# A change to a kernel

A Trainium2 kernel in Tile. Each change is traced through the code before it is run; then its result is given, and at the end why.

## The inputs

From the reference program:

~~~python
D_MODEL = 1024
BATCH = 1
SEQ = 512
DEPTH = 1
N_META = 16
BLOCK = 128
WINDOW = 128
ATTN_PAD = BLOCK - N_META
ATTN_WIDTH = D_MODEL // 2
HEAD_DIM = 64
N_Q_HEADS = ATTN_WIDTH // HEAD_DIM
N_KV_HEADS = 2
GQA = N_Q_HEADS // N_KV_HEADS
KV_WIDTH = N_KV_HEADS * HEAD_DIM
SSM_WIDTH = D_MODEL - ATTN_WIDTH
SSM_CH = 16
SSM_GROUPS = SSM_WIDTH // SSM_CH
SSM_STATE = 64
DT_MIN = 0.001
DT_MAX = 0.1
IN_WIDTH = ATTN_WIDTH + 2 * KV_WIDTH + SSM_WIDTH
PEER_HEADS = 8
PEER_N_KEYS = 128
PEER_EXPERTS = PEER_N_KEYS * PEER_N_KEYS
PEER_TOPK = 16
PEER_DK = 256
PEER_HALF = PEER_DK // 2
PEER_CHUNK = 256
NORM_EPS = 1e-6
MASK_VALUE = -1e30
kernel_name = "hymba_swa_s5_peer_block"
~~~

The reference program's inputs, by name, type and shape:

~~~text
x: float32 [1, 512, 1024]
meta_tokens: float32 [16, 1024]
norm1_g: float32 [1, 1024]
w_in: float32 [1, 1024, 1280]
q_norm_g: float32 [1, 64]
k_norm_g: float32 [1, 64]
attn_sinks: float32 [1, 8]
ssm_a_re: float32 [1, 32, 64]
ssm_a_im: float32 [1, 32, 64]
ssm_log_dt: float32 [1, 32]
ssm_b_re: float32 [1, 32, 64, 16]
ssm_b_im: float32 [1, 32, 64, 16]
ssm_c_re: float32 [1, 32, 16, 64]
ssm_c_im: float32 [1, 32, 16, 64]
ssm_d: float32 [1, 512]
ssm_glu_w: float32 [1, 512, 512]
ssm_glu_b: float32 [1, 512]
attn_out_g: float32 [1, 512]
ssm_out_g: float32 [1, 512]
w_out: float32 [1, 1024, 1024]
norm2_g: float32 [1, 1024]
peer_w_query: float32 [1, 1024, 2048]
peer_sub_keys: float32 [1, 8, 2, 128, 128]
peer_u: float32 [1, 16384, 1024]
peer_v: float32 [1, 16384, 1024]
~~~

## The kernel

This version passes the check below. Parts that the changes do not touch are left out, as marked.

~~~python
import contextlib
import numpy as np
import concourse.bass as bass
from concourse import mybir
F32 = mybir.dt.float32
F32R = mybir.dt.float32r
F16 = mybir.dt.float16
I32 = mybir.dt.int32
U32 = mybir.dt.uint32
AF = mybir.ActivationFunctionType
ALU = mybir.AluOpType
AX = mybir.AxisListType
PSUM = bass.MemoryType.PSUM
D = 1024
T = 512
NB = 4
KD = 8
META = 16
EPS = 1e-6
NEG = -1e30
PERM = [0, 4, 1, 5, 2, 6, 3, 7]
APERM = [0, 1, 4, 5, 2, 3, 6, 7]
PI = 3.141592653589793
MAGIC = 12582912.0
def consts():
    i = np.arange(128)
    ident = np.eye(128, dtype=np.float32)
    own = np.where(i[None, :] <= i[:, None], 0.0, NEG).astype(np.float32)
    prev = np.where(i[None, :] > i[:, None], 0.0, NEG).astype(np.float32)
    rep = np.zeros((128, 128), np.float32)
    rep[i % 16, i] = 1.0
    col = np.arange(512)
    bd = ((i[:, None] // 16) == (col[None, :] // 64)).astype(np.float32)
    id16 = np.zeros((128, 16), np.float32)
    id16[i, i % 16] = 1.0
    return dict(consts=np.concatenate([ident, prev, own, rep, bd], 1)), id16
def pack(I):
    A = {k: np.asarray(v)[0] if k != "meta_tokens" else np.asarray(v) for k, v in I.items()}
    c = np.ascontiguousarray
    P = {}
# ... lines 41 to 52 left out
    st = lambda m: c(m.reshape(16, 2, 64).transpose(1, 2, 0).reshape(128, 16))
# ... lines 54 to 80 left out
    return P
def split(nc, hi, lo, src, scale=None):
    if scale is None:
        nc.scalar.copy(hi, src)
        nc.vector.tensor_tensor(lo, src, hi.bitcast(F32), op=ALU.subtract)
    else:
        nc.scalar.activation(hi, src, AF.Copy, scale=scale)
        nc.vector.scalar_tensor_tensor(lo, src, scale, hi.bitcast(F32), op0=ALU.mult, op1=ALU.subtract)
def rsqrt(nc, pool, out, x, n, scale, eps, name, parts=128):
    m = pool.tile([128, n], F32, name=name + "_m", tag="rs_m")[:parts]
    y = pool.tile([128, n], F32, name=name + "_y", tag="rs_y")[:parts]
    t = pool.tile([128, n], F32, name=name + "_t", tag="rs_t")[:parts]
    nc.vector.tensor_scalar(m, x, scale, eps, op0=ALU.mult, op1=ALU.add)
    nc.scalar.activation(y, m, AF.Ln)
    nc.scalar.activation(y, y, AF.Exp, scale=-0.5)
    nc.vector.tensor_tensor(t, y, y, op=ALU.mult)
    nc.vector.scalar_tensor_tensor(t, t, -0.5, m, op0=ALU.mult, op1=ALU.mult)
    nc.vector.scalar_tensor_tensor(out, t, 1.5, y, op0=ALU.add, op1=ALU.mult)
SL = 576
def front(tc, I, bounce, hcd, ident, cst, sl):
    nc = tc.nc
    V, S, E, G = nc.vector, nc.scalar, nc.tensor, nc.sync
    with contextlib.ExitStack() as ctx:
        P0 = ctx.enter_context(tc.tile_pool(name="f0", bufs=1))
        TM = ctx.enter_context(tc.tile_pool(name="ftm", bufs=3))
        PA = ctx.enter_context(tc.tile_pool(name="pA", bufs=4, space=PSUM))
        PB = ctx.enter_context(tc.tile_pool(name="pB", bufs=4, space=PSUM))
        mid = ctx.enter_context(contextlib.ExitStack())
        SP = mid.enter_context(tc.tile_pool(name="fS", bufs=1))
        def shaped(t, shape):
            n = int(np.prod(shape[1:]))
            ax = " ".join("abcd"[:len(shape) - 1])
            return t[:shape[0], :n].rearrange("p (%s) -> p %s" % (ax, ax),
                                              **{"abcd"[i]: shape[1 + i] for i in range(1, len(shape) - 1)})
        def b8(name, shape):
            return shaped(SP.tile([128, 2112], F32, name=name, tag="b8", bufs=5), shape)
        def big(name):
            return SP.tile([128, 4096], F32, name=name, tag="big", bufs=2)
        def pb(name):
            return PB.tile([128, 512], F32, name=name, tag="pb")
        def pa(name):
            return PA.tile([128, 512], F32, name=name, tag="pa")
        def small(name, shape=(128, 16)):
            return P0.tile(list(shape), F32, name=name)
        def tt(o, a, b, op):
            V.tensor_tensor(o, a, b, op=op)
        def cmul(or_, oi, ar, ai, br, bi, t1, t2, conj=False):
            tt(t1, ar, br, ALU.mult)
            tt(t2, ai, bi, ALU.mult)
            tt(or_, t1, t2, ALU.add if conj else ALU.subtract)
            tt(t1, ai, br, ALU.mult)
            tt(t2, ar, bi, ALU.mult)
            tt(oi, t1, t2, ALU.subtract if conj else ALU.add)
        pk = P0.tile([128, 110], F32, name="pk")
# ... lines 135 to 139 left out
        ones = P0.tile([128, 128], F32, name="ones")
        V.memset(ones, 1.0)
        xh, xl, kvw, wq, wu = [], [], [], [], []
        def load_x(k):
            raw = sl(f"xr{k}")
            G.dma_start(raw[:, :META + T], I["xT"][:, k])
            xh.append(sl(f"xh{k}", F32R)[:, :META + T])
            xl.append(sl(f"xl{k}", F32R)[:, :META + T])
            split(nc, xh[k], xl[k], raw[:, :META + T])
        def load_w(nm, k, into):
            raw = sl(f"{nm}r{k}")
            G.dma_start(raw[:, :512], I[nm][:, k])
# ... lines 152 to 158 left out
            else:
                split(nc, hi, lo, raw[:, :512], g1[:, k:k + 1])
                into.append((hi, lo))
        def prod3(o, lh, ll, rh, rl, first, last):
            E.matmul(o, lh, rh, start=first, stop=False)
            E.matmul(o, lh, rl, start=False, stop=False)
            E.matmul(o, ll, rh, start=False, stop=last)
# ... lines 166 to 175 left out
        ss = P0.tile([128, 10], F32, name="ss1")
# ... lines 177 to 185 left out
        r1 = P0.tile([128, 5], F32, name="r1")
        rsqrt(nc, TM, r1, ss[:, 0:5], 5, 1.0 / D, EPS, "r1")
        v_sb = P0.tile([128, NB, 128], F32, name="v_sb")
        k_sb = P0.tile([128, 5, 128], F32, name="k_sb")
        vm = P0.tile([128, 128], F32, name="vm")
# ... lines 191 to 205 left out
        for n in range(NB):
            dg = TM.tile([128, 128], F32, name="dg", tag="dg")
            V.tensor_scalar(dg, ident, r1[:, n:n + 1], None, op0=ALU.mult)
            E.matmul(ps_r[:, n * 128:(n + 1) * 128], ones, dg, start=True, stop=True)
        dg = TM.tile([128, 128], F32, name="dg", tag="dg")
# ... lines 211 to 242 left out
        V.tensor_scalar(kk, kk, MAGIC, None, op0=ALU.subtract)
        c1 = 6.28125
        c2 = float(np.float32(2 * PI - c1))
# ... lines 246 to 277 left out
        bcp = P0.tile([128, 4, 16, 16], F32, name="bcp")
# ... lines 279 to 284 left out
        WT = big("WT").rearrange("p (g r n) -> p g r n", g=16, r=2)
# ... lines 286 to 313 left out
        EE = b8("EE", [128, 2, 16, 66])
        er, ei = EE[:, 0], EE[:, 1]
        TE = b8("TE", [128, 2, 16, 66])
# ... lines 317 to 361 left out
        SS = b8("SS", [128, 2, 16, 66])
        sr, si = SS[:, 0], SS[:, 1]
        for (ga, gb) in ((0, 6), (6, 11), (11, 16)):
# ... lines 365 to 384 left out
        for q4 in range(4):
            p = pb("ps_y")
            for gi in range(4):
                g = q4 * 4 + gi
                for g2 in range(2):
# ... lines 390 to 394 left out
                    E.matmul(o, si[ks, g, 1:65], vi[q4][ks, gi, 1:9].rearrange("p j q -> p (j q)"), start=False,
                             stop=True)
            S.activation(z[:, :, q4 * 4:q4 * 4 + 4].rearrange("p j g q -> p g j q"),
                         p.rearrange("p (g j q) -> p g j q", g=4, j=8), AF.Gelu)
# ... lines 399 to 402 left out
        for gb in range(2):
            for jq in range(2):
                p = pb("ps_zt")
                for jj in range(4):
                    j = jq * 4 + jj
                    E.transpose(p[:, jj * 128:jj * 128 + 128], z[:, j, gb * 8:gb * 8 + 8].rearrange("p g q -> p (g q)"),
                                ident)
                for g2 in range(2):
                    S.copy(zT[:, 2 * gb + g2].rearrange("p (c j) -> p j c", j=8)[:, jq * 4:jq * 4 + 4],
                           p.rearrange("p (j g c) -> p j g c", j=4, g=2)[:, :, g2])
        hb = small("hb", (128, 4))
        V.tensor_scalar(hb, glu_b, 0.5, None, op0=ALU.mult)
        mh = [sl(f"mh{k}", F32R)[:, :T] for k in range(KD)]
        ml = [sl(f"ml{k}", F32R)[:, :T] for k in range(KD)]
        for t in range(4):
# ... lines 418 to 420 left out
            sg = sl("sg")[:, :512]
            S.activation(sg, p, AF.Tanh, bias=hb[:, t:t + 1], scale=0.5)
            V.scalar_tensor_tensor(z2[:, t], sg, 1.0, zT[:, t], op0=ALU.add, op1=ALU.mult)
            split(nc, mh[4 + t], ml[4 + t], z2[:, t])
        p_ss = pb("ps_ss")
        for t in range(4):
            S.activation(zT[:, t], z2[:, t], AF.Square)
        for n in range(NB):
            for t in range(4):
                E.matmul(p_ss[:, n:n + 1], zT[:, t, n * 128:n * 128 + 128], ones[:, 0:1], start=(t == 0), stop=(t == 3))
# ... lines 431 to 434 left out
        V.tensor_scalar(r_s, r_s, 0.5, None, op0=ALU.mult)
        kT = P0.tile([128, T], F32, name="kT")
        kTm = P0.tile([128, META], F32, name="kTm")
        vbd = P0.tile([128, 512], F32, name="vbd")
        kq = small("kq", (128, 1))
        tt(kq, qg, kg, ALU.mult)
        V.tensor_scalar(kq, kq, 0.125, None, op0=ALU.mult)
        def head_norm(name, x, nh, parts=128):
            sq = sl(name + "sq")[:parts, :nh * 64]
            S.activation(sq, x, AF.Square)
            ms = TM.tile([128, 10], F32, name="hms", tag="hms")[:parts, :nh]
            V.tensor_reduce(ms, sq.rearrange("p (h d) -> p h d", d=64), axis=AX.X, op=ALU.add)
            o = TM.tile([128, 10], F32, name="hsc", tag="hsc")[:parts, :nh]
            rsqrt(nc, TM, o, ms, nh, 1.0 / 64, EPS, name, parts)
            x3 = x.rearrange("p (h d) -> p h d", d=64)
            V.tensor_tensor(x3, x3, o[:, :, None].to_broadcast([parts, nh, 64]), op=ALU.mult)
        head_norm("hk", k_sb[:, 0:4].rearrange("p n d -> p (n d)"), 8)
        head_norm("hm", k_sb[:META, 4], 2, META)
        p = pb("ps_kt")
        for n in range(NB):
            E.transpose(p[:, n * 128:n * 128 + 128], k_sb[:, n], ident)
        S.activation(kT, p, AF.Copy, scale=kq)
        p = pb("ps_mt")
        E.transpose(p[:, :META], k_sb[:META, 4], ident[:META, :META])
        S.activation(kTm, p[:, :META], AF.Copy, scale=kq)
        E.matmul(p[:, 128:256], rep[:META], vm[:META], start=True, stop=True)
        for a in range(2):
            cs = slice(256 * a, 256 * a + 256)
            V.tensor_tensor(vbd[:, cs].rearrange("p (v i d) -> p v i d", v=2, i=2),
                            p[:, 128:256].rearrange("p (v d) -> p v d", v=2)[:, :, None].to_broadcast([128, 2, 2, 64]),
                            bdm[:, cs].rearrange("p (v i d) -> p v i d", v=2, i=2), op=ALU.mult)
        ssa = small("ssa", (128, 4))
        for n in range(NB):
            head_norm("hq", q_sb[n], 8)
            p = pb("ps_qt")
            for i in range(4):
                E.transpose(p[:, i * 128:i * 128 + 128], q_sb[n][:, i * 128:i * 128 + 128], ident)
            qT = shaped(sl("qT"), [128, 4, 128])
            S.copy(qT, p.rearrange("p (i t) -> p i t", i=4))
            w0 = 1 if n == 0 else 0
            lo = 128 * w0
            k0 = (n - 1) * 128 + lo
            s = [shaped(sl("sc"), [128, 2, 272]) for i in range(4)]
            mx = TM.tile([128, 8], F32, name="mx", tag="mx")
            pm = [pb("ps_sm0"), pb("ps_sm1")]
            for a in range(2):
                p = [pb("ps_s0"), pb("ps_s1")]
                for ii in range(2):
                    i = 2 * a + ii
                    for kv in range(2):
                        ks = slice(64 * kv, 64 * kv + 64)
                        E.matmul(p[kv][:, 256 * ii + lo:256 * ii + 256], qT[ks, i], kT[ks, k0:n * 128 + 128],
                                 start=True, stop=True)
                    for kv in range(2):
                        ks = slice(64 * kv, 64 * kv + 64)
                        E.matmul(pm[kv][:, i * 16:i * 16 + 16], qT[ks, i], kTm[ks], start=True, stop=True)
                for kv in range(2):
                    V.tensor_tensor(s[2 * a + kv][:, :, lo:256], p[kv].rearrange("p (v k) -> p v k", v=2)[:, :, lo:],
                                    mask[:, None, lo:].to_broadcast([128, 2, 256 - lo]), op=ALU.add)
            for i in range(4):
                S.copy(s[i][:, :, 256:],
                       pm[i % 2][:, (i // 2) * 32:(i // 2) * 32 + 32].rearrange("p (h m) -> p h m", m=16))
                V.tensor_reduce(mx[:, 2 * i:2 * i + 2], s[i][:, :, lo:], axis=AX.X, op=ALU.max)
            tt(mx, mx, sinks, ALU.max)
            es = TM.tile([128, 8], F32, name="es", tag="es")
            tt(es, sinks, mx, ALU.subtract)
            S.activation(es, es, AF.Exp)
            V.tensor_scalar(mx, mx, -1.0, None, op0=ALU.mult)
            sm = TM.tile([128, 8], F32, name="sm", tag="sm")
            for h in range(8):
                e = s[h // 2][:, h % 2, lo:]
                S.activation(e, e, AF.Exp, bias=mx[:, h:h + 1], accum_out=sm[:, h:h + 1])
            tt(sm, sm, es, ALU.add)
            V.reciprocal(sm, sm)
            smt = TM.tile([128, 128], F32, name="smt", tag="smt")
            for i in range(4):
                V.tensor_copy(smt[:, 32 * i:32 * i + 32].rearrange("p (h m) -> p h m", m=16), s[i][:, :, 256:])
            p = pb("ps_ptm")
            E.transpose(p[:, :128], smt, ident)
            pTm = TM.tile([128, 128], F32, name="pTm", tag="pTm")
            S.copy(pTm, p[:, :128])
            po = pa("ps_o")
            E.matmul(po, pTm, vbd, start=True, stop=False)
            for i in range(4):
                p = pb("ps_pt")
                pv = p.rearrange("p (v w q) -> p v w q", v=2, w=2)
                pT = shaped(sl("pT"), [128, 2, 2, 128])
                for h in range(2):
                    for w in range(w0, 2):
                        E.transpose(pv[:, h, w], s[i][:, h, w * 128:w * 128 + 128], ident)
                (S.copy if i % 2 else V.tensor_copy)(pT[:, :, w0:], pv[:, :, w0:])
                vs = slice(64 * (i % 2), 64 * (i % 2) + 64)
                for h in range(2):
                    o = po[:, (2 * i + h) * 64:(2 * i + h) * 64 + 64]
                    for w in range(w0, 2):
                        E.matmul(o, pT[:, h, w], v_sb[:, n - 1 + w, vs], start=False,
                                 stop=(i == 3 and h == 1 and w == 1))
            at = sl("at")[:, :512]
            V.tensor_tensor(at.rearrange("p (h d) -> p h d", d=64), po.rearrange("p (h d) -> p h d", d=64),
                            sm[:, :, None].to_broadcast([128, 8, 64]), op=ALU.mult)
            sq = sl("asq")[:, :512]
            S.activation(sq, at, AF.Square, accum_out=ssa[:, n:n + 1])
            p = pb("ps_at")
            for i in range(4):
                E.transpose(p[:, i * 128:i * 128 + 128], at[:, i * 128:i * 128 + 128], ident)
            for i in range(4):
                split(nc, mh[i][:, n * 128:n * 128 + 128], ml[i][:, n * 128:n * 128 + 128], p[:, i * 128:i * 128 + 128])
# ... lines 542 to 544 left out
        WO = ctx.enter_context(tc.tile_pool(name="fW", bufs=1))
        wo = {}
        for k in range(KD):
            for hf in range(2):
                raw = WO.tile([128, 512], F32, name=f"wor{k}{hf}", tag="wor", bufs=3)
                G.dma_start(raw, I["w_out"][:, k, hf * 512:hf * 512 + 512])
                wo[k, hf] = (WO.tile([128, 512], F32R, name=f"woh{k}{hf}"), WO.tile([128, 512], F32R, name=f"wol{k}{hf}"))
                split(nc, *wo[k, hf], raw, go[:, k:k + 1])
        g2b = WO.tile([128, D], F32, name="g2b")
        G.dma_start(g2b, I["g2"])
        ss2 = small("ss2", (128, 8))
        h2 = [[sl(f"h2{n}{hf}")[:, :512] for hf in range(2)] for n in range(NB)]
        hTh = [sl(f"hTh{k}", F32R)[:, :T] for k in range(KD)]
        hTl = [sl(f"hTl{k}", F32R)[:, :T] for k in range(KD)]
        for n in range(NB):
            for hf in range(2):
                G.dma_start(h2[n][hf], I["xrow"][n * 128:n * 128 + 128, hf * 512:hf * 512 + 512])
        for n in range(NB):
            ts = slice(n * 128, n * 128 + 128)
            junk = sl("junk")
            hcn = WO.tile([128, D], F32, name=f"hc{n}", tag="hc", bufs=2)
# ... lines 566 to 573 left out
            r2 = TM.tile([128, 1], F32, name="r2", tag="r2")
            tt(r2, ss2[:, 2 * n:2 * n + 1], ss2[:, 2 * n + 1:2 * n + 2], ALU.add)
            rsqrt(nc, TM, r2, r2, 1, 1.0 / D, EPS, "r2")
            for hf in range(2):
# ... lines 578 to 580 left out
                for i in range(4):
                    d0 = (4 * hf + i) * 128
                    E.transpose(p[:, i * 128:i * 128 + 128], hcn[:, d0:d0 + 128], ident)
                for i in range(4):
                    split(nc, hTh[4 * hf + i][:, ts], hTl[4 * hf + i][:, ts], p[:, i * 128:i * 128 + 128])
            G.dma_start(hcd[ts], hcn)
        return h2, hTh, hTl
def query(tc, I, sl, hTh, hTl, W, TK, KT, PQ, PS):
    nc = tc.nc
    V, S, E, G = nc.vector, nc.scalar, nc.tensor, nc.sync
    keys = TK.tile([128, 16, 128], F32, name="keys")
    G.dma_start(keys, I["keysT"])
    it16 = TK.tile([128, 16], F32, name="it16")
    G.dma_start(it16, I["iota"][:, :16])
    v16 = TK.tile([128, NB, 16, 16], F32, name="v16")
    x16 = TK.tile([128, NB, 16, 16], U32, name="x16")
    for ct in range(16):
        raw = W.tile([128, KD, 128], F32, name=f"wqr{ct}", tag="raw", bufs=2)
        G.dma_start(raw, I["w_query"][ct])
        hi = W.tile([128, KD, 128], F32R, name=f"wqh{ct}", tag="uh", bufs=2)
        lo = W.tile([128, KD, 128], F32R, name=f"wql{ct}", tag="ul", bufs=2)
        split(nc, hi, lo, raw)
        p = PS.tile([128, 512], F32, name="ps_qq", tag="s")
        for k in range(KD):
            E.matmul(p, hi[:, k], hTh[k], start=(k == 0), stop=False)
            E.matmul(p, hi[:, k], hTl[k], start=False, stop=False)
            E.matmul(p, lo[:, k], hTh[k], start=False, stop=(k == KD - 1))
        qT = sl("qqT")[:, :T]
        S.copy(qT, p)
        p = PQ.tile([128, 512], F32, name="ps_qs", tag="q")
        for n in range(NB):
            E.matmul(p[:, n * 128:n * 128 + 128], qT[:, n * 128:n * 128 + 128], keys[:, ct], start=True, stop=True)
        sc = sl("qsc")[:, :T]
        S.copy(sc, p)
        for n in range(NB):
            s = sc[:, n * 128:n * 128 + 128]
            top16(nc, v16[:, n, ct], x16[:, n, ct], s)
    i1 = KT.tile([128, NB, 128], F32, name="i1")
    i2 = KT.tile([128, NB, 128], F32, name="i2")
    gt = KT.tile([128, NB, 128], F32, name="gt")
    for n in range(NB):
        a = v16[:, n].rearrange("p (h w) k -> p h w k", w=2)
        v1, v2 = a[:, :, 0], a[:, :, 1]
        xf = TK.tile([128, 16, 16], F32, name="xf", tag="xf", bufs=1)
        V.tensor_copy(xf, x16[:, n])
        xf2 = xf.rearrange("p (h w) k -> p h w k", w=2)
        cand = TK.tile([128, 8, 80], F32, name="cand", tag="cand", bufs=1)
        V.tensor_tensor(cand[:, :, 0:16], v2, v1[:, :, 0:1].to_broadcast([128, 8, 16]), op=ALU.add)
        for h in range(8):
            V.tensor_tensor(cand[:, h, 16:72].rearrange("p (a b) -> p a b", b=8),
                            v1[:, h, 1:8, None].to_broadcast([128, 7, 8]),
                            v2[:, h, None, 0:8].to_broadcast([128, 7, 8]), op=ALU.add)
        V.tensor_tensor(cand[:, :, 72:80], v1[:, :, 8:16], v2[:, :, 0:1].to_broadcast([128, 8, 8]), op=ALU.add)
        sc = TK.tile([128, 8, 16], F32, name="tsc", tag="tsc", bufs=1)
        ci = TK.tile([128, 8, 16], U32, name="tci", tag="tci", bufs=1)
        for h in range(8):
            top16(nc, sc[:, h], ci[:, h], cand[:, h])
        g = gt[:, n].rearrange("p (h k) -> p h k", k=16)
        V.tensor_tensor(g, sc, sc[:, :, 0:1].to_broadcast([128, 8, 16]), op=ALU.subtract)
        S.activation(g, g, AF.Exp)
        sm = TK.tile([128, 8], F32, name="gsm", tag="gsm", bufs=2)
        V.tensor_reduce(sm, g, axis=AX.X, op=ALU.add)
        V.reciprocal(sm, sm)
        V.tensor_tensor(g, g, sm[:, :, None].to_broadcast([128, 8, 16]), op=ALU.mult)
        ri = TK.tile([128, 8, 16], U32, name="ri", tag="ri", bufs=1)
        V.tensor_scalar(ri, ci, 3, None, op0=ALU.logical_shift_right)
        V.tensor_scalar(ci, ci, 7, None, op0=ALU.bitwise_and)
        r, c, m9, t = (TK.tile([128, 8, 16], F32, name=x, tag=x, bufs=1) for x in ("tr", "tc", "tm", "tt"))
        V.tensor_copy(r, ri)
        V.tensor_copy(c, ci)
        V.scalar_tensor_tensor(m9, r, 9.0, c, op0=ALU.is_ge, op1=ALU.mult)
        V.scalar_tensor_tensor(c, m9, -1.0, c, op0=ALU.mult, op1=ALU.add)
        V.tensor_scalar(t, r, 1.0, 8.0, op0=ALU.is_equal, op1=ALU.mult)
        V.tensor_tensor(c, c, t, op=ALU.add)
        V.tensor_scalar(r, r, -1.0, 0.0, op0=ALU.add, op1=ALU.max)
        V.tensor_tensor(r, r, m9, op=ALU.add)
        oh = TK.tile([128, 8, 16, 16], F32, name="oh", tag="oh", bufs=1)
        for rank, w, o in ((r, 0, i1), (c, 1, i2)):
            for h in range(8):
                V.tensor_tensor(oh[:, h], it16[:, None].to_broadcast([128, 16, 16]),
                                rank[:, h, :, None].to_broadcast([128, 16, 16]), op=ALU.is_equal)
                V.tensor_tensor(oh[:, h], oh[:, h], xf2[:, h, w, None].to_broadcast([128, 16, 16]), op=ALU.mult)
            V.tensor_reduce(o[:, n].rearrange("p (h k) -> p h k", k=16), oh, axis=AX.X, op=ALU.add)
    return i1, i2, gt
def top16(nc, vals, idx, s):
    V = nc.vector
    V.max(vals[:, 0:8], s)
    V.max_index(idx[:, 0:8], vals[:, 0:8], s)
    V.match_replace(s, vals[:, 0:8], s, -3e38)
    V.max(vals[:, 8:16], s)
    V.max_index(idx[:, 8:16], vals[:, 8:16], s)
TS = 16
NG = 24
BC = 4
GS = 32768.0
def build_g(tc, I, i1, i2, gt, gd, GP, PG, ident):
    nc = tc.nc
    V, S, E, G = nc.vector, nc.scalar, nc.tensor, nc.sync
    itf = GP.tile([128, 128], F32, name="itf")
    G.dma_start(itf, I["iota"])
    ith = GP.tile([128, 128], F16, name="ith")
    V.tensor_copy(ith, itf)
    for n in range(3):
        T3 = GP.tile([128, 3, 128], F32, name=f"T3{n}", tag="T3", bufs=2)
        p = PG.tile([128, 512], F32, name="ps_t3", tag="g")
        for x, src in enumerate((i1, i2, gt)):
            E.transpose(p[:, x * 128:x * 128 + 128], src[:, n], ident)
        S.copy(T3[:, 0:2], p[:, 0:256].rearrange("p (a b) -> p a b", a=2))
        S.activation(T3[:, 2], p[:, 256:384], AF.Copy, scale=GS)
        gh16 = GP.tile([128, 128], F16, name=f"gh16{n}", tag="gh16", bufs=2)
        gh = GP.tile([128, 128], F32, name=f"gh{n}", tag="gh", bufs=2)
        gl = GP.tile([128, 128], F32, name=f"gl{n}", tag="gl", bufs=2)
        V.tensor_copy(gh16, T3[:, 2])
        V.tensor_copy(gh, gh16)
        V.tensor_tensor(gl, T3[:, 2], gh, op=ALU.subtract)
        for tg in range(8):
            st = GP.tile([128, 128, TS], F32, name="gst", tag="gst", bufs=2)
            for q in range(TS // 4):
                p = PG.tile([128, 512], F32, name="ps_g", tag="g")
                for x in range(4):
                    t = tg * TS + q * 4 + x
                    a, bh, bl = (GP.tile([128, 128], F16, name=z, tag=z, bufs=4) for z in ("ga", "gbh", "gbl"))
                    V.tensor_scalar(a, ith, T3[:, 0, t:t + 1], None, op0=ALU.is_equal)
                    V.tensor_scalar(bh, ith, T3[:, 1, t:t + 1], gh[:, t:t + 1], op0=ALU.is_equal, op1=ALU.mult)
                    V.tensor_scalar(bl, ith, T3[:, 1, t:t + 1], gl[:, t:t + 1], op0=ALU.is_equal, op1=ALU.mult)
                    E.matmul(p[:, x * 128:x * 128 + 128], a, bh, start=True, stop=False)
                    E.matmul(p[:, x * 128:x * 128 + 128], a, bl, start=False, stop=True)
                S.copy(st[:, :, q * 4:q * 4 + 4].rearrange("p b t -> p t b"), p.rearrange("p (t b) -> p t b", t=4))
            G.dma_start(gd[n * 8 + tg], st)
def body(tc, I, out, NS=39, AHEAD=12):
    nc = tc.nc
    V, S, E, G = nc.vector, nc.scalar, nc.tensor, nc.sync
    bounce = nc.dram_tensor("bounce", (32, 16, 8, 66), F32, kind="Internal").ap()
    hcd = nc.dram_tensor("hc_rows", (T, D), F32, kind="Internal").ap()
    gd = nc.dram_tensor("gates", (NG, 128, 128, TS), F32, kind="Internal").ap()
    with contextlib.ExitStack() as ctx:
        C = ctx.enter_context(tc.tile_pool(name="top", bufs=1))
        slp = ctx.enter_context(tc.tile_pool(name="slots", bufs=1))
        def sl(name, dt=F32):
            return slp.tile([128, SL], dt, name=name, tag="slot", bufs=NS)
        cst = C.tile([128, 1024], F32, name="cst")
        ident = C.tile([128, 128], F32, name="ident")
        G.dma_start(ident, I["consts"][:, :128])
        h2, hTh, hTl = front(tc, I, bounce, hcd, ident, cst, sl)
        W = ctx.enter_context(tc.tile_pool(name="W", bufs=1))
        KT = ctx.enter_context(tc.tile_pool(name="KT", bufs=1))
        PS = ctx.enter_context(tc.tile_pool(name="PS", bufs=2, space=PSUM))
        def s_block(b):
            raw = W.tile([128, KD, 128], F32, name=f"ur{b}", tag="raw", bufs=2)
            G.dma_start(raw, I["uT"][b])
            hi = W.tile([128, KD, 128], F32R, name=f"uh{b}", tag="uh", bufs=2)
            lo = W.tile([128, KD, 128], F32R, name=f"ul{b}", tag="ul", bufs=2)
            split(nc, hi, lo, raw)
            p = PS.tile([128, 512], F32, name=f"ps_s{b}", tag="s")[:, :384]
            for k in range(KD):
                E.matmul(p, hi[:, k], hTh[k][:, :384], start=(k == 0), stop=False)
                E.matmul(p, hi[:, k], hTl[k][:, :384], start=False, stop=False)
                E.matmul(p, lo[:, k], hTh[k][:, :384], start=False, stop=(k == KD - 1))
            s = sl(f"s{b}")[:, :384]
            S.activation(s, p, AF.Gelu)
            return s
        with contextlib.ExitStack() as c2:
            PQ = c2.enter_context(tc.tile_pool(name="PQ", bufs=2, space=PSUM))
            TK = c2.enter_context(tc.tile_pool(name="TK", bufs=1))
            i1, i2, gt = query(tc, I, sl, hTh, hTl, W, TK, KT, PQ, PS)
        idx = KT.tile([128, 128], I32, name="idx")
        V.scalar_tensor_tensor(idx, i1[:, 3], 128.0, i2[:, 3], op0=ALU.mult, op1=ALU.add)
        with contextlib.ExitStack() as c2:
            GP = c2.enter_context(tc.tile_pool(name="GP", bufs=1))
            PG = c2.enter_context(tc.tile_pool(name="PG", bufs=4, space=PSUM))
            build_g(tc, I, i1, i2, gt, gd, GP, PG, ident)
            ss = [s_block(b) for b in range(AHEAD)]
        W2 = ctx.enter_context(tc.tile_pool(name="W2", bufs=1))
        PACC = ctx.enter_context(tc.tile_pool(name="PACC", bufs=1, space=PSUM))
        acc = [[PACC.tile([128, 512], F32, name=f"acc{n}{h}") for h in range(2)] for n in range(3)]
        hcr = W2.tile([128, D], F32, name="hcr")
        G.dma_start(hcr, hcd[384:512])
        junk = W2.tile([128, D], F32, name="junkg")
        dots = W2.tile([128, 128], F32, name="dots")
        ac3 = W2.tile([128, D], F32, name="ac3")
        for h in range(2):
            V.tensor_copy(ac3[:, h * 512:h * 512 + 512], h2[3][h])
        def g_row(table, k):
            t = W2.tile([128, D], F32, name="grow", tag="grow", bufs=4)
            nc.gpsimd.indirect_dma_start(out=t, out_offset=None, in_=table,
                                         in_offset=bass.IndirectOffsetOnAxis(ap=idx[:, k:k + 1], axis=0))
            return t
        def g_step(i):
            c, j = divmod(i, 64)
            if j < 32:
                k = c * 32 + j
                t = g_row(I["u_rows"], k)
                V.tensor_tensor_reduce(junk, t, hcr, 1.0, 0.0, op0=ALU.mult, op1=ALU.add, accum_out=dots[:, k:k + 1])
                if j == 31:
                    cs = slice(c * 32, c * 32 + 32)
                    S.activation(dots[:, cs], dots[:, cs], AF.Gelu)
                    V.tensor_tensor(dots[:, cs], dots[:, cs], gt[:, 3, cs], op=ALU.mult)
            else:
                k = c * 32 + j - 32
                t = g_row(I["v_rows"], k)
                V.scalar_tensor_tensor(ac3, t, dots[:, k:k + 1], ac3, op0=ALU.mult, op1=ALU.add)
        gc = None
        for b in range(128):
            if b % BC == 0:
                gc = W2.tile([128, NG, BC, TS], F32, name=f"gc{b}", tag="gc", bufs=2)
                G.dma_start(gc, gd[:, :, b:b + BC].rearrange("g p b t -> p g b t"))
            raw = W.tile([128, D], F32, name=f"vr{b}", tag="raw", bufs=2)
            G.dma_start(raw, I["v"][b])
            vh = W2.tile([128, D], F32R, name=f"vh{b}", tag="vh", bufs=2)
            vl = W2.tile([128, D], F32R, name=f"vl{b}", tag="vl", bufs=2)
            split(nc, vh, vl, raw)
            s = ss[b]
            s3 = s.rearrange("p (g t) -> p g t", t=TS)
            V.scalar_tensor_tensor(s3, gc[:, :, b % BC], 1.0 / GS, s3, op0=ALU.mult, op1=ALU.mult)
            ph = W2.tile([128, 384], F32R, name=f"ph{b}", tag="ph", bufs=2)
            pl = W2.tile([128, 384], F32R, name=f"pl{b}", tag="pl", bufs=2)
            split(nc, ph, pl, s)
            for n in range(3):
                ts = slice(n * 128, n * 128 + 128)
                for h in range(2):
                    cs = slice(h * 512, h * 512 + 512)
                    E.matmul(acc[n][h], ph[:, ts], vh[:, cs], start=(b == 0), stop=False)
                    E.matmul(acc[n][h], ph[:, ts], vl[:, cs], start=False, stop=False)
                    E.matmul(acc[n][h], pl[:, ts], vh[:, cs], start=False, stop=(b == 127))
            if b + AHEAD < 128:
                ss.append(s_block(b + AHEAD))
# ... lines 807 to 814 left out
def kernel(**inputs):
    import concourse.bacc as bacc
    import concourse.tile as tile
    from concourse.bass_utils import run_bass_kernel_spmd
    arrays = pack(inputs)
    nc = bacc.Bacc("TRN2", target_bir_lowering=False, num_devices=1)
    ins = {k: nc.dram_tensor(f"in_{k}_dram", v.shape, mybir.dt.from_np(v.dtype), kind="ExternalInput").ap()
           for k, v in arrays.items()}
    out = nc.dram_tensor("out_0_dram", (T, D), F32, kind="ExternalOutput").ap()
    with tile.TileContext(nc) as tc:
        body(tc, ins, out)
    r = run_bass_kernel_spmd(nc, [{f"in_{k}_dram": v for k, v in arrays.items()}], core_ids=[0])
    return r.results[0]["out_0_dram"][None]
~~~

## The check

Each version is built for the chip and then run in the instruction-level simulator with its race detector on. The run must end, and the outputs must be finite and agree with the reference within bounds. A version can fail by a data race, a semaphore race, a deadlock, NaN or inf, wrong values, a read of memory that it has not written, or a refusal by the build. The simulator fills memory that was never written with NaN and refuses most reads of bytes that still belong to an earlier tile. Tile gives a tile its slot at its first write; tiles of one tag take their slots in the order in which the code first writes them, while other ready work may be reordered; a deadlock over slots is found when the kernel is built.

## Change 1, to the kernel above

~~~diff
--- before.py
+++ after.py
@@ -585,15 +585,18 @@
                     split(nc, hTh[4 * hf + i][:, ts], hTl[4 * hf + i][:, ts], p[:, i * 128:i * 128 + 128])
             G.dma_start(hcd[ts], hcn)
         return h2, hTh, hTl
-def query(tc, I, sl, hTh, hTl, W, TK, KT, PQ, PS):
-    nc = tc.nc
-    V, S, E, G = nc.vector, nc.scalar, nc.tensor, nc.sync
+def top16(nc, vals, idx, s):
+    V = nc.vector
+    V.max(vals[:, 0:8], s)
+    V.max_index(idx[:, 0:8], vals[:, 0:8], s)
+    V.match_replace(s, vals[:, 0:8], s, -3e38)
+    V.max(vals[:, 8:16], s)
+    V.max_index(idx[:, 8:16], vals[:, 8:16], s)
+def scores(nc, I, sl, hTh, hTl, W, TK, PQ, PS):
+    S, E, G = nc.scalar, nc.tensor, nc.sync
     keys = TK.tile([128, 16, 128], F32, name="keys")
     G.dma_start(keys, I["keysT"])
-    it16 = TK.tile([128, 16], F32, name="it16")
-    G.dma_start(it16, I["iota"][:, :16])
-    v16 = TK.tile([128, NB, 16, 16], F32, name="v16")
-    x16 = TK.tile([128, NB, 16, 16], U32, name="x16")
+    s3 = TK.tile([128, 16, 128], F32, name="s3")
     for ct in range(16):
         raw = W.tile([128, KD, 128], F32, name=f"wqr{ct}", tag="raw", bufs=2)
         G.dma_start(raw, I["w_query"][ct])
@@ -610,109 +613,99 @@
         p = PQ.tile([128, 512], F32, name="ps_qs", tag="q")
         for n in range(NB):
             E.matmul(p[:, n * 128:n * 128 + 128], qT[:, n * 128:n * 128 + 128], keys[:, ct], start=True, stop=True)
-        sc = sl("qsc")[:, :T]
-        S.copy(sc, p)
-        for n in range(NB):
-            s = sc[:, n * 128:n * 128 + 128]
-            top16(nc, v16[:, n, ct], x16[:, n, ct], s)
-    i1 = KT.tile([128, NB, 128], F32, name="i1")
-    i2 = KT.tile([128, NB, 128], F32, name="i2")
-    gt = KT.tile([128, NB, 128], F32, name="gt")
-    for n in range(NB):
-        a = v16[:, n].rearrange("p (h w) k -> p h w k", w=2)
-        v1, v2 = a[:, :, 0], a[:, :, 1]
-        xf = TK.tile([128, 16, 16], F32, name="xf", tag="xf", bufs=1)
-        V.tensor_copy(xf, x16[:, n])
-        xf2 = xf.rearrange("p (h w) k -> p h w k", w=2)
-        cand = TK.tile([128, 8, 80], F32, name="cand", tag="cand", bufs=1)
-        V.tensor_tensor(cand[:, :, 0:16], v2, v1[:, :, 0:1].to_broadcast([128, 8, 16]), op=ALU.add)
-        for h in range(8):
-            V.tensor_tensor(cand[:, h, 16:72].rearrange("p (a b) -> p a b", b=8),
-                            v1[:, h, 1:8, None].to_broadcast([128, 7, 8]),
-                            v2[:, h, None, 0:8].to_broadcast([128, 7, 8]), op=ALU.add)
-        V.tensor_tensor(cand[:, :, 72:80], v1[:, :, 8:16], v2[:, :, 0:1].to_broadcast([128, 8, 8]), op=ALU.add)
-        sc = TK.tile([128, 8, 16], F32, name="tsc", tag="tsc", bufs=1)
-        ci = TK.tile([128, 8, 16], U32, name="tci", tag="tci", bufs=1)
-        for h in range(8):
-            top16(nc, sc[:, h], ci[:, h], cand[:, h])
-        g = gt[:, n].rearrange("p (h k) -> p h k", k=16)
-        V.tensor_tensor(g, sc, sc[:, :, 0:1].to_broadcast([128, 8, 16]), op=ALU.subtract)
-        S.activation(g, g, AF.Exp)
-        sm = TK.tile([128, 8], F32, name="gsm", tag="gsm", bufs=2)
-        V.tensor_reduce(sm, g, axis=AX.X, op=ALU.add)
-        V.reciprocal(sm, sm)
-        V.tensor_tensor(g, g, sm[:, :, None].to_broadcast([128, 8, 16]), op=ALU.mult)
-        ri = TK.tile([128, 8, 16], U32, name="ri", tag="ri", bufs=1)
-        V.tensor_scalar(ri, ci, 3, None, op0=ALU.logical_shift_right)
-        V.tensor_scalar(ci, ci, 7, None, op0=ALU.bitwise_and)
-        r, c, m9, t = (TK.tile([128, 8, 16], F32, name=x, tag=x, bufs=1) for x in ("tr", "tc", "tm", "tt"))
-        V.tensor_copy(r, ri)
-        V.tensor_copy(c, ci)
-        V.scalar_tensor_tensor(m9, r, 9.0, c, op0=ALU.is_ge, op1=ALU.mult)
-        V.scalar_tensor_tensor(c, m9, -1.0, c, op0=ALU.mult, op1=ALU.add)
-        V.tensor_scalar(t, r, 1.0, 8.0, op0=ALU.is_equal, op1=ALU.mult)
-        V.tensor_tensor(c, c, t, op=ALU.add)
-        V.tensor_scalar(r, r, -1.0, 0.0, op0=ALU.add, op1=ALU.max)
-        V.tensor_tensor(r, r, m9, op=ALU.add)
-        oh = TK.tile([128, 8, 16, 16], F32, name="oh", tag="oh", bufs=1)
-        for rank, w, o in ((r, 0, i1), (c, 1, i2)):
-            for h in range(8):
-                V.tensor_tensor(oh[:, h], it16[:, None].to_broadcast([128, 16, 16]),
-                                rank[:, h, :, None].to_broadcast([128, 16, 16]), op=ALU.is_equal)
-                V.tensor_tensor(oh[:, h], oh[:, h], xf2[:, h, w, None].to_broadcast([128, 16, 16]), op=ALU.mult)
-            V.tensor_reduce(o[:, n].rearrange("p (h k) -> p h k", k=16), oh, axis=AX.X, op=ALU.add)
-    return i1, i2, gt
-def top16(nc, vals, idx, s):
-    V = nc.vector
-    V.max(vals[:, 0:8], s)
-    V.max_index(idx[:, 0:8], vals[:, 0:8], s)
-    V.match_replace(s, vals[:, 0:8], s, -3e38)
-    V.max(vals[:, 8:16], s)
-    V.max_index(idx[:, 8:16], vals[:, 8:16], s)
+        sc = sl("qsc")[:, :384]
+        S.copy(sc, p[:, :384])
+        S.copy(s3[:, ct], p[:, 384:])
+        yield ct, sc, s3
+def pick(nc, n, v16, x16, TK, it, i1, i2, g):
+    V, S = nc.vector, nc.scalar
+    a = v16.rearrange("p (h w) k -> p h w k", w=2)
+    v1, v2 = a[:, :, 0], a[:, :, 1]
+    xe = TK.tile([128, 2, 8, 16, 16], F16, name="xe", tag="xe", bufs=1)
+    for w in range(2):
+        S.copy(xe[:, w], x16.rearrange("p (h w) k -> p h w k", w=2)[:, :, w, :, None].to_broadcast([128, 8, 16, 16]))
+    cand = TK.tile([128, 8, 80], F32, name="cand", tag="cand", bufs=1)
+    V.tensor_tensor(cand[:, :, 0:16], v2, v1[:, :, 0:1].to_broadcast([128, 8, 16]), op=ALU.add)
+    V.tensor_tensor(cand[:, :, 16:72].rearrange("p h (a b) -> p h a b", b=8),
+                    v1[:, :, 1:8, None].to_broadcast([128, 8, 7, 8]),
+                    v2[:, :, None, 0:8].to_broadcast([128, 8, 7, 8]), op=ALU.add)
+    V.tensor_tensor(cand[:, :, 72:80], v1[:, :, 8:16], v2[:, :, 0:1].to_broadcast([128, 8, 8]), op=ALU.add)
+    sc = TK.tile([128, 8, 16], F32, name="tsc", tag="tsc", bufs=1)
+    ci = TK.tile([128, 8, 16], U32, name="tci", tag="tci", bufs=1)
+    for h in range(8):
+        top16(nc, sc[:, h], ci[:, h], cand[:, h])
+    g = g.rearrange("p (h k) -> p h k", k=16)
+    V.tensor_tensor(g, sc, sc[:, :, 0:1].to_broadcast([128, 8, 16]), op=ALU.subtract)
+    S.activation(g, g, AF.Exp)
+    sm = TK.tile([128, 8], F32, name="gsm", tag="gsm", bufs=2)
+    V.tensor_reduce(sm, g, axis=AX.X, op=ALU.add)
+    V.reciprocal(sm, sm)
+    V.tensor_tensor(g, g, sm[:, :, None].to_broadcast([128, 8, 16]), op=ALU.mult)
+    ri = TK.tile([128, 8, 16], U32, name="ri", tag="ri", bufs=1)
+    V.tensor_scalar(ri, ci, 3, None, op0=ALU.logical_shift_right)
+    V.tensor_scalar(ci, ci, 7, None, op0=ALU.bitwise_and)
+    r, c, m9, t = (TK.tile([128, 8, 16], F32, name=x, tag=x, bufs=1) for x in ("tr", "tc", "tm", "tt"))
+    rk = TK.tile([128, 2, 8, 16], F16, name="rk", tag="rk", bufs=1)
+    V.tensor_copy(r, ri)
+    V.tensor_copy(c, ci)
+    V.scalar_tensor_tensor(m9, r, 9.0, c, op0=ALU.is_ge, op1=ALU.mult)
+    V.tensor_tensor(c, c, m9, op=ALU.subtract)
+    V.tensor_scalar(t, r, 1.0, 8.0, op0=ALU.is_equal, op1=ALU.mult)
+    V.tensor_tensor(rk[:, 1], c, t, op=ALU.add)
+    V.tensor_scalar(r, r, -1.0, 0.0, op0=ALU.add, op1=ALU.max)
+    V.tensor_tensor(rk[:, 0], r, m9, op=ALU.add)
+    oh = TK.tile([128, 2, 8, 16, 16], F16, name="oh", tag="oh", bufs=1)
+    for w, o in ((0, i1), (1, i2)):
+        e = oh[:, w]
+        V.tensor_tensor(e, it[:, None].to_broadcast([128, 8, 16, 16]),
+                        rk[:, w, :, None].to_broadcast([128, 8, 16, 16]), op=ALU.is_equal)
+        V.tensor_tensor(e, e, xe[:, w], op=ALU.mult)
+        for m in (8, 4, 2):
+            V.tensor_tensor(e[:, :, :m], e[:, :, :m], e[:, :, m:2 * m], op=ALU.add)
+        V.tensor_tensor(o.rearrange("p (h k) -> p h k", k=16), e[:, :, 0], e[:, :, 1], op=ALU.add)
 TS = 16
 NG = 24
 BC = 4
 GS = 32768.0
-def build_g(tc, I, i1, i2, gt, gd, GP, PG, ident):
-    nc = tc.nc
+def build_g(nc, n, i1, i2, gt, gd, GP, PG, itx, ident):
     V, S, E, G = nc.vector, nc.scalar, nc.tensor, nc.sync
-    itf = GP.tile([128, 128], F32, name="itf")
-    G.dma_start(itf, I["iota"])
-    ith = GP.tile([128, 128], F16, name="ith")
-    V.tensor_copy(ith, itf)
-    for n in range(3):
-        T3 = GP.tile([128, 3, 128], F32, name=f"T3{n}", tag="T3", bufs=2)
-        p = PG.tile([128, 512], F32, name="ps_t3", tag="g")
-        for x, src in enumerate((i1, i2, gt)):
-            E.transpose(p[:, x * 128:x * 128 + 128], src[:, n], ident)
-        S.copy(T3[:, 0:2], p[:, 0:256].rearrange("p (a b) -> p a b", a=2))
-        S.activation(T3[:, 2], p[:, 256:384], AF.Copy, scale=GS)
-        gh16 = GP.tile([128, 128], F16, name=f"gh16{n}", tag="gh16", bufs=2)
-        gh = GP.tile([128, 128], F32, name=f"gh{n}", tag="gh", bufs=2)
-        gl = GP.tile([128, 128], F32, name=f"gl{n}", tag="gl", bufs=2)
-        V.tensor_copy(gh16, T3[:, 2])
-        V.tensor_copy(gh, gh16)
-        V.tensor_tensor(gl, T3[:, 2], gh, op=ALU.subtract)
-        for tg in range(8):
-            st = GP.tile([128, 128, TS], F32, name="gst", tag="gst", bufs=2)
-            for q in range(TS // 4):
+    p = PG.tile([128, 512], F32, name="ps_t3", tag="g")
+    for x, src in enumerate((i1, i2, gt)):
+        E.transpose(p[:, x * 128:x * 128 + 128], src, ident)
+    iT = GP.tile([128, 2, 128], F16, name=f"iT{n}", tag="iT", bufs=2)
+    gT = GP.tile([128, 128], F32, name=f"gT{n}", tag="gT", bufs=2)
+    S.copy(iT, p[:, 0:256].rearrange("p (a b) -> p a b", a=2))
+    S.activation(gT, p[:, 256:384], AF.Copy, scale=GS)
+    gh = GP.tile([128, 128], F16, name=f"gh{n}", tag="gh", bufs=2)
+    gl = GP.tile([128, 128], F16, name=f"gl{n}", tag="gl", bufs=2)
+    V.tensor_copy(gh, gT)
+    V.tensor_tensor(gl, gT, gh, op=ALU.subtract)
+    for tg in range(128 // TS):
+        st = GP.tile([128, 128, TS], F32, name="gst", tag="gst", bufs=2)
+        for o in range(TS // 8):
+            t0 = tg * TS + o * 8
+            row = lambda z: z[:, None, t0:t0 + 8].to_broadcast([128, 128, 8])
+            a, e, bh, bl = (GP.tile([128, 128, 8], F16, name=z, tag=z, bufs=2) for z in ("ga", "ge", "gbh", "gbl"))
+            V.tensor_tensor(a, itx, row(iT[:, 0]), op=ALU.is_equal)
+            V.tensor_tensor(e, itx, row(iT[:, 1]), op=ALU.is_equal)
+            V.tensor_tensor(bh, e, row(gh), op=ALU.mult)
+            V.tensor_tensor(bl, e, row(gl), op=ALU.mult)
+            for q in range(2):
                 p = PG.tile([128, 512], F32, name="ps_g", tag="g")
                 for x in range(4):
-                    t = tg * TS + q * 4 + x
-                    a, bh, bl = (GP.tile([128, 128], F16, name=z, tag=z, bufs=4) for z in ("ga", "gbh", "gbl"))
-                    V.tensor_scalar(a, ith, T3[:, 0, t:t + 1], None, op0=ALU.is_equal)
-                    V.tensor_scalar(bh, ith, T3[:, 1, t:t + 1], gh[:, t:t + 1], op0=ALU.is_equal, op1=ALU.mult)
-                    V.tensor_scalar(bl, ith, T3[:, 1, t:t + 1], gl[:, t:t + 1], op0=ALU.is_equal, op1=ALU.mult)
-                    E.matmul(p[:, x * 128:x * 128 + 128], a, bh, start=True, stop=False)
-                    E.matmul(p[:, x * 128:x * 128 + 128], a, bl, start=False, stop=True)
-                S.copy(st[:, :, q * 4:q * 4 + 4].rearrange("p b t -> p t b"), p.rearrange("p (t b) -> p t b", t=4))
-            G.dma_start(gd[n * 8 + tg], st)
-def body(tc, I, out, NS=39, AHEAD=12):
+                    t = q * 4 + x
+                    E.matmul(p[:, x * 128:x * 128 + 128], a[:, :, t], bh[:, :, t], start=True, stop=False)
+                    E.matmul(p[:, x * 128:x * 128 + 128], a[:, :, t], bl[:, :, t], start=False, stop=True)
+                t = o * 8 + q * 4
+                S.copy(st[:, :, t:t + 4].rearrange("p b t -> p t b"), p.rearrange("p (t b) -> p t b", t=4))
+        G.dma_start(gd[n * (128 // TS) + tg], st)
+def body(tc, I, out, NS=39, KEEP=10, SPILL=34):
     nc = tc.nc
     V, S, E, G = nc.vector, nc.scalar, nc.tensor, nc.sync
     bounce = nc.dram_tensor("bounce", (32, 16, 8, 66), F32, kind="Internal").ap()
     hcd = nc.dram_tensor("hc_rows", (T, D), F32, kind="Internal").ap()
     gd = nc.dram_tensor("gates", (NG, 128, 128, TS), F32, kind="Internal").ap()
+    sd = nc.dram_tensor("s_spill", (max(SPILL, 1), 128, 384), F32, kind="Internal").ap()
     with contextlib.ExitStack() as ctx:
         C = ctx.enter_context(tc.tile_pool(name="top", bufs=1))
         slp = ctx.enter_context(tc.tile_pool(name="slots", bufs=1))
@@ -725,6 +718,8 @@
         W = ctx.enter_context(tc.tile_pool(name="W", bufs=1))
         KT = ctx.enter_context(tc.tile_pool(name="KT", bufs=1))
         PS = ctx.enter_context(tc.tile_pool(name="PS", bufs=2, space=PSUM))
+        AHEAD = KEEP + SPILL
+        ss = {}
         def s_block(b):
             raw = W.tile([128, KD, 128], F32, name=f"ur{b}", tag="raw", bufs=2)
             G.dma_start(raw, I["uT"][b])
@@ -738,18 +733,50 @@
                 E.matmul(p, lo[:, k], hTh[k][:, :384], start=False, stop=(k == KD - 1))
             s = sl(f"s{b}")[:, :384]
             S.activation(s, p, AF.Gelu)
-            return s
+            if KEEP <= b < AHEAD:
+                G.dma_start(sd[b - KEEP], s)
+            else:
+                ss[b] = s
+        def s_load(b):
+            if KEEP <= b < AHEAD:
+                ss[b] = sl(f"sr{b}")[:, :384]
+                G.dma_start(ss[b], sd[b - KEEP])
+        i1 = KT.tile([128, NB, 128], F32, name="i1")
+        i2 = KT.tile([128, NB, 128], F32, name="i2")
+        gt = KT.tile([128, NB, 128], F32, name="gt")
+        idx = KT.tile([128, 128], I32, name="idx")
         with contextlib.ExitStack() as c2:
+            TK = c2.enter_context(tc.tile_pool(name="TK", bufs=1))
+            GP = c2.enter_context(tc.tile_pool(name="GP", bufs=1))
             PQ = c2.enter_context(tc.tile_pool(name="PQ", bufs=2, space=PSUM))
-            TK = c2.enter_context(tc.tile_pool(name="TK", bufs=1))
-            i1, i2, gt = query(tc, I, sl, hTh, hTl, W, TK, KT, PQ, PS)
-        idx = KT.tile([128, 128], I32, name="idx")
-        V.scalar_tensor_tensor(idx, i1[:, 3], 128.0, i2[:, 3], op0=ALU.mult, op1=ALU.add)
-        with contextlib.ExitStack() as c2:
-            GP = c2.enter_context(tc.tile_pool(name="GP", bufs=1))
             PG = c2.enter_context(tc.tile_pool(name="PG", bufs=4, space=PSUM))
-            build_g(tc, I, i1, i2, gt, gd, GP, PG, ident)
-            ss = [s_block(b) for b in range(AHEAD)]
+            itf = TK.tile([128, 128], F32, name="itf")
+            G.dma_start(itf, I["iota"])
+            it = TK.tile([128, 16, 16], F16, name="it")
+            V.tensor_copy(it, itf[:, :16, None].to_broadcast([128, 16, 16]))
+            itx = GP.tile([128, 128, 8], F16, name="itx")
+            V.tensor_copy(itx, itf[:, :, None].to_broadcast([128, 128, 8]))
+            v16 = TK.tile([128, NB, 16, 16], F32, name="v16")
+            x16 = TK.tile([128, NB, 16, 16], U32, name="x16")
+            for ct, sc, s3 in scores(nc, I, sl, hTh, hTl, W, TK, PQ, PS):
+                for n in range(3):
+                    top16(nc, v16[:, n, ct], x16[:, n, ct], sc[:, n * 128:n * 128 + 128])
+            sb = iter(range(AHEAD))
+            def some_s(k):
+                for _ in range(k):
+                    b = next(sb, None)
+                    if b is not None:
+                        s_block(b)
+            for n in range(NB):
+                if n == 3:
+                    for ct in range(16):
+                        top16(nc, v16[:, n, ct], x16[:, n, ct], s3[:, ct])
+                pick(nc, n, v16[:, n], x16[:, n], TK, it, i1[:, n], i2[:, n], gt[:, n])
+                if n < 3:
+                    build_g(nc, n, i1[:, n], i2[:, n], gt[:, n], gd, GP, PG, itx, ident)
+                some_s(14)
+            V.scalar_tensor_tensor(idx, i1[:, 3], 128.0, i2[:, 3], op0=ALU.mult, op1=ALU.add)
+            some_s(AHEAD)
         W2 = ctx.enter_context(tc.tile_pool(name="W2", bufs=1))
         PACC = ctx.enter_context(tc.tile_pool(name="PACC", bufs=1, space=PSUM))
         acc = [[PACC.tile([128, 512], F32, name=f"acc{n}{h}") for h in range(2)] for n in range(3)]
@@ -784,12 +811,13 @@
             if b % BC == 0:
                 gc = W2.tile([128, NG, BC, TS], F32, name=f"gc{b}", tag="gc", bufs=2)
                 G.dma_start(gc, gd[:, :, b:b + BC].rearrange("g p b t -> p g b t"))
+            s_load(b)
             raw = W.tile([128, D], F32, name=f"vr{b}", tag="raw", bufs=2)
             G.dma_start(raw, I["v"][b])
             vh = W2.tile([128, D], F32R, name=f"vh{b}", tag="vh", bufs=2)
             vl = W2.tile([128, D], F32R, name=f"vl{b}", tag="vl", bufs=2)
             split(nc, vh, vl, raw)
-            s = ss[b]
+            s = ss.pop(b)
             s3 = s.rearrange("p (g t) -> p g t", t=TS)
             V.scalar_tensor_tensor(s3, gc[:, :, b % BC], 1.0 / GS, s3, op0=ALU.mult, op1=ALU.mult)
             ph = W2.tile([128, 384], F32R, name=f"ph{b}", tag="ph", bufs=2)
@@ -803,7 +831,7 @@
                     E.matmul(acc[n][h], ph[:, ts], vl[:, cs], start=False, stop=False)
                     E.matmul(acc[n][h], pl[:, ts], vh[:, cs], start=False, stop=(b == 127))
             if b + AHEAD < 128:
-                ss.append(s_block(b + AHEAD))
+                s_block(b + AHEAD)
             g_step(2 * b)
             g_step(2 * b + 1)
         for n in range(3):
~~~

### Trace

1. The diff in order, without judgement.
   - `top16` moves up. `query` becomes the generator `scores`, with a new TK tile `s3` [128,16,128]; `qsc` shrinks to 384 columns.
   - `pick` replaces the per-n tail: F16 `xe`, `rk` and `oh`, 4-D operands, a tree sum.
   - `build_g` works per n, with F16 `iT`, `gh`, `gl`, tags ga/ge/gbh/gbl [128,128,8], and `itx`.
   - `body`: AHEAD=12 becomes KEEP=10, SPILL=34. New DRAM `sd`, dict `ss`, `s_load`. TK, GP, PQ and PG are open together.
   - Main loop: `s_load(b)`, `ss.pop(b)`, `s_block(b + AHEAD)` with AHEAD=44. Tag "slot" still has NS=39.

2. Does SBUF still hold the joined phase? In bytes per partition:
   - slots 39·2304 = 89856; top 4096+512 = 4608; W 6·4096 = 24576; KT 3·2048+512 = 6656.
   - TK: keys, s3, xe, oh 4·8192 = 32768; itf and it 1024; v16 and x16 8192; cand 2560; tsc and tci 1024; gsm 64; ri 512; four F32 temporaries 2048; rk 512. Sum 48704.
   - GP: itx 2048; iT 1024; gT 1024; gh and gl 1024; gst 16384; four tags at two buffers of 2048, 16384. Sum 37888.
   - The total is 212288. The Trainium skill's SBUF page gives 224 − 16, about 208 KiB, which leaves about 500 bytes. It fits, narrowly.

3. PSUM: PS 2 + PQ 2 + PG 4 = 8 banks; later PS 2 + PACC 6 = 8. Each tile is one 2 KiB bank. In `build_g` the pair `start=True` / `start=False` for one x runs to its end before the next x starts, so clearing the bank's bits hurts no open group.

4. Are the wider operands legal and right? `it[:, None]` gives [128,1,16,16] and `rk[:, w, :, None]` gives [128,8,1,16]; both broadcast to partition plus three free dims, the rank that the unchanged `vbd` multiply uses with a real zero step. At (h, j, k) the compare is j == rank[h,k], and `xe` holds x16[h,j] for every k. The halvings m=8,4,2 and the last add sum over j. One term is nonzero and at most 127, exact in F16. `c - m9` equals the old `-m9 + c`. No operand here goes through GpSimd, and PSUM is read only by ScalarE.

5. In `build_g`, could F16 for `gl` lose the gate? gT is at most 32768, below the F16 maximum. `gh` rounds it, and `gl` holds a residual of at most 16 with its own eleven significant bits. Together they carry about 22 bits. `a[:, :, t]` steps 8 elements, inside the column-step range the Trainium skill's TensorE page gives for fast weight load. Store index: tg=0, o=0, q=1 writes columns 4..7; o=1, q=1 writes 12..15; the last store goes to gd[23]. All 24 groups are written.

6. First writers. `v16[:, 0..2]` is filled for all 16 ct inside the generator loop. `v16[:, 3]` is filled from `s3` when n == 3, before `pick`. `s3` survives as the loop variable, and all 16 of its columns are written by `S.copy(s3[:, ct], p[:, 384:])`. idx is computed after pick(3).

7. Prologue slots. Held from front: h2 8, hTh 8, hTl 8 = 24, leaving 15. `some_s(14)` four times covers b=0..43. Blocks 0..9 stay in slots: 34 held. Blocks 10..43 each take one slot, are stored to sd[0..33] and release it. qqT and qsc are transient and precede them. Five slots rotate, so the prologue goes through. Each `sd[b - KEEP]` is written before its `s_load` read and tracked as a DRAM dependence; indices run 0..33 of 34.

8. Main loop: how many slots does it hold? At b the code takes `sr{b}` when 10 <= b < 44, consumes block b, then runs `s_block(b + 44)`. Index b+44 is never below 44, so the branch is always `ss[b] = s` and the block stays resident.
   - b=0: s0 consumed, s44 made. Held: s1..s9 and s44, 10.
   - b=9: held s44..s53, 10.
   - b=10: sr10 comes from DRAM and goes again; s54 is made. Held: 11. Nothing resident was consumed.
   - b=14: held s44..s58, 15.
   - b=43 would need s44..s87, 44 tiles.
   From b=10 to b=43 each trip adds one resident tile and frees none, because s44 is first read at b=44.

9. Room available: 39 − 24 = 15, or 17 once both `h2[3]` tiles are released by the copies into `ac3`. At b=15, sr15 is the 16th and s59 fits. At b=16, sr16 is the 17th; s60 takes its place after its split: 17 held. At b=17, sr17 has no slot. The holders are hTh/hTl (read by every later `s_block`, up to s127), h2[0..2], and s44..s60.
   The tail of `body` is partly left out, so the last use of h2[0..2] is not visible. Even with all of h2 free, 39 − 16 = 23 slots are fewer than the 44 wanted, and the jam comes a few trips later.

10. Can reordering free s44 early? Its readers are the b=44 gate multiply and `split(nc, ph, pl, s)`. They need gc44 and ph44/pl44, whose tags have two buffers and are first written in code order, behind ph17, ph18 and so on. ph17 needs sr17, and sr17 needs a slot. s44's release therefore waits on ph44, that on ph17, that on sr17, and sr17 on s44 or a neighbour. The cycle is closed. Tag raw (two buffers: vr17, ur61, ...) runs in the same code order, so it offers no way around.

11. Is the old count consistent with this? With AHEAD=12, 24 + 12 = 36 slots were held, steady because each trip freed one and added one. The spill breaks that balance: block 44 is made at b=0 and kept for 44 trips.

12. Weighing. Space, banks, operand ranks and values hold as printed. The slot demand exceeds 39 on every schedule, even under the most generous assumption about the unseen lines. The scheduler should find no slot for sr17 or close to it while building, before any simulation. The forecast is a deadlock over tag "slot"; the main remaining alternative is a space refusal, given the margin of about 500 bytes.

Verdict before the run: it deadlocks (chance of passing: 3 in 100).

### Result

The version deadlocked.

~~~text
DeadlockException: Deadlock detected!
Tile gc24_9130 (needed by I-9131, InstDMACopy from kernel.py::813) is waiting for a slot of tag 'gc' of pool 'W2' (bufs=2); all of that tag's slots are held by gc16_8534, gc20_8832.
Tile sr17_8610 (needed by I-8611, InstDMACopy from kernel.py::743) is waiting for a slot of tag 'slot' of pool 'slots' (bufs=39); all of that tag's slots are held by h200_2637, h201_2638, h210_2639, h211_2640, h220_2641, h221_2642, hTh0_2645, hTh1_2646, hTh2_2647, hTh3_2648, hTh4_2649, hTh5_2650, hTh6_2651, hTh7_2652, hTl0_2653, hTl1_2654, hTl2_2655, hTl3_2656, hTl4_2657, hTl5_2658, hTl6_2659, hTl7_2660, s44_7422, s45_7494, s46_7566, s47_7638, s48_7712, s49_7784, s50_7856, s51_7928, s52_8002, s53_8074, s54_8148, s55_8222, s56_8298, s57_8372, s58_8446, s59_8520, s60_8598.
Tile vh19_8762 (needed by I-8764, InstTensorCopy from kernel.py::84) is waiting for a slot of tag 'vh' of pool 'W2' (bufs=2); all of that tag's slots are held by vh17_8614, vh18_8688.
Tile ps_s63_8795 (needed by I-8796, InstMatmult from kernel.py::731) is waiting for a slot of tag 's' of pool 'PS' (bufs=2); all of that tag's slots are held by ps_s61_8647, ps_s62_8721.
Tile ur64_8865 (needed by I-8866, InstDMACopy from kernel.py::725) is waiting for a slot of tag 'raw' of pool 'W' (bufs=2); all of that tag's slots are held by vr19_8760, vr20_8836.
If the tiles on a line above must be live at the same time, raise bufs= for their tag or give some of them another tag.
  line 852, in kernel: with tile.TileContext(nc) as tc:
~~~

## Trying a fix

Steps 8 and 9 found it: sr17 meets 39 holders: 6 h2, 16 hTh/hTl, and 17 tiles s44 to s60, made 44 trips early by `s_block(b + AHEAD)`. Resident blocks must lead by only KEEP; starting them at trip 34 supplies that without more spill.

~~~diff
--- before.py
+++ after.py
@@ -831,6 +831,6 @@
                     E.matmul(acc[n][h], ph[:, ts], vl[:, cs], start=False, stop=False)
                     E.matmul(acc[n][h], pl[:, ts], vh[:, cs], start=False, stop=(b == 127))
-            if b + AHEAD < 128:
-                s_block(b + AHEAD)
+            if AHEAD <= b + KEEP < 128:
+                s_block(b + KEEP)
             g_step(2 * b)
             g_step(2 * b + 1)
~~~

Trips 34 to 117 make blocks 44 to 127 once each, ten trips before use. With at most 24 long-lived tiles, ten resident blocks leave five slots for the reloads and the next block. The spill of blocks 10 to 43 is untouched, as are all pool sizes. The remaining risk is a fault that the build never reached, such as wrong values or a race in the new F16 gate code, but the trace's arithmetic there holds. Chance of passing: 87 in 100.

The patched version passed the check.

The run confirms that the build now finds slots on every trip, and that the F16 gate code, which the first build never brought to a run, agrees with the reference; the patched version was not run on a chip. It cures the fault for the check. The try's "must lead by only KEEP" is too strict: the message shows 22 long-lived holders, which leaves 17 slots, so a lead somewhat above ten would also leave room for a reload; that was not tried. The patch gives up making any block during trips 0 to 33, and the lead of 44. Spilling later blocks too, through a larger `sd`, is another possible fix, not tried.

## Why change 1 failed

The rule that decides the case is in the stated check: Tile gives a tile its slot at its first write, tiles of one tag are first written in code order, and a deadlock over slots is found at build. What protected these lines before was a balance: each trip consumed one resident block and `ss.append(s_block(b + AHEAD))` made one, with `AHEAD` = 12. The reload range broke that balance.

On a chip. The build stops while the instructions are being ordered, so no program exists and nothing reaches a chip.

The trace in hindsight. The forecast was right. Steps 8 to 10 decided it: one resident tile gained per trip from b=10, seventeen free slots, "At b=17, sr17 has no slot", exactly the tile named. Step 11 is false in "24 + 12 = 36 slots were held, steady": the copies into `ac3` release both `h2[3]` tiles in the old loop too, so the steady count is 22 + 12 = 34. The conclusion about the lost balance stands. Step 9 was open on the left-out last use of h2[0..2]; the message shows all six held. The narrow margin of step 2 did not stop the build: the patched version passed with the same pools. No second fault showed.

To carry over. When a look-ahead is deepened by spilling part of it to DRAM, count the resident tiles per trip over the reload range: a producer still running the full depth ahead adds a tile while each reload frees only its own slot.
